# A change to a kernel

A Trainium2 kernel in Tile. Each change is traced through the code before it is run; then its result is given, and at the end why.

## The inputs

From the reference program:

~~~python
D_MODEL = 1024
BATCH = 1
SEQ = 1024
DEPTH = 1
DEC_BATCH = 1
DEC_SEQ = 1024
PAST_LEN = 128
N_MEM = 256
DA_HEADS = 4
DA_DH = D_MODEL // 16
DA_DV = 2 * DA_DH
DA_W = DA_HEADS * DA_DV
CV_W = D_MODEL // 4
CONV_K = 3
MX_HEADS = 4
MX_DH = D_MODEL // 16
MX_W = MX_HEADS * MX_DH
MIX_W = DA_W + CV_W + MX_W
QK_W = 2 * DA_HEADS * DA_DH
SPLITS = (QK_W, QK_W, DA_W, DA_W, CV_W, CV_W, CV_W, CV_W, MX_W, MX_W)
IN_W = sum(SPLITS)
ROPE_THETA = 500000.0
ROT_DIM = DA_DH // 4
Q_BLOCK = 128
ALPHA = (2 * DEPTH) ** 0.25
BETA = (8 * DEPTH) ** -0.25
LN_EPS = 1e-5
kernel_name = "hybrid_diffattn_shortconv_memxattn_encoder"
_first_inputs = setup_inputs
_narrow_inputs = setup_inputs
~~~

The reference program's inputs, by name, type and shape:

~~~text
x_prompt: float32 [1, 1024, 1024]
x_sample: float32 [1, 1024, 1024]
mem_prompt: float32 [1, 256, 1024]
mem_sample: float32 [1, 256, 1024]
in_ln_g: float32 [1024]
in_ln_b: float32 [1024]
w_in: float32 [1, 1024, 3584]
w_mem_kv: float32 [1, 1024, 512]
lam_q1: float32 [1, 64]
lam_k1: float32 [1, 64]
lam_q2: float32 [1, 64]
lam_k2: float32 [1, 64]
subln_g: float32 [1, 128]
conv_w: float32 [1, 3, 256]
w_o: float32 [1, 1024, 1024]
ln_g: float32 [1, 1024]
ln_b: float32 [1, 1024]
~~~

## The kernel

This version passes the check below. Parts that the changes do not touch are left out, as marked.

~~~python
import heapq
import math
from contextlib import ExitStack
import numpy as np
import concourse.bass as bass
import concourse.tile as tile
from concourse import mybir
from concourse.masks import make_identity
from concourse._compat import with_exitstack
F32 = mybir.dt.float32
F32R = mybir.dt.float32r
AF = mybir.ActivationFunctionType
ALU = mybir.AluOpType
AX = mybir.AxisListType
PSUM = bass.MemoryType.PSUM
DRAM = bass.MemoryType.DRAM
P = 128
D = 1024
S = 1024
HS = 512
KB = D // P
H = 4
DH = 64
NMEM = 256
ROT = 16
THETA = 500000.0
ALPHA = 2.0 ** 0.25
EPS = 1e-5
LAM_INIT = 0.8 - 0.6 * math.exp(0.0)
QSCALE = DH ** -0.5
Q0, K0, V0, G0 = 0, 512, 1024, 1536
CB, CC, CH, CG = 2048, 2304, 2560, 2816
QM, GM = 3072, 3328
MKV = 3584
X1, X2, X3 = 3000, 4200, 6200
PD = 1000
TX = (8600, 10600, 14400, 16400, 20500, 22500, 26500, 28500)
TN, TM = 2300, 4500
N0, N1 = 19700, 34000
P2 = 2000
WS = 2500, 5000
W0, W1 = 2500, 1500
LAG = 2200
FD = 800
# ... lines 45 to 50 stand in the diff
WD = 2600
SETS = (("Q", 4), ("K", 4), ("V", 4), ("G", 4), ("CB", 2), ("CC", 2), ("CH", 2), ("CG", 2),
        ("QM", 2), ("GM", 2), ("MK", 2), ("MV", 2))
TILE = {}
for _n, _c in SETS:
    for _j in range(_c):
        TILE[_n, _j] = len(TILE)
NT = len(TILE)
SWAP = list(range(8, 16)) + list(range(8)) + list(range(16, 32))
MEMORDER = (0, 2, 1, 3)
def rope_tables():
    inv = (np.float32(THETA) ** (-np.arange(0, ROT, 2, dtype=np.float32) / np.float32(ROT))).astype(np.float32)
    ang = np.arange(S, dtype=np.float32)[:, None] * inv[None, :]
    cos, sin = np.cos(ang).astype(np.float32).T, np.sin(ang).astype(np.float32).T
    out = np.zeros((P, 2, S), np.float32)
# ... lines 66 to 70 left out
class Flow:
    def __init__(self):
        self.t, self.n, self.due = 0.0, 0, []
    def pe(self, ns):
        self.t += ns
        while self.due and self.due[0][0] <= self.t:
            heapq.heappop(self.due)[2]()
    def after(self, ns, fn):
        done = []
        def once():
            if not done:
                done.append(True)
                fn()
        self.n += 1
        heapq.heappush(self.due, (self.t + ns, self.n, once))
        return once
# ... lines 87 to 91 left out
def encoder(ctx, tc, x0, x1, xt1, memt, wt, wo, cols, lam4, rope, ln_rows, y0, y1):
    nc = tc.nc
    X, Y = (x0, x1), (y0, y1)
    fl = Flow()
    after = fl.after
    ctx.enter_context(tc.manual_schedule())
    pool = ctx.enter_context(tc.tile_pool(name="sb", bufs=1))
    dram = ctx.enter_context(tc.tile_pool(name="dr", bufs=1, space=DRAM))
    psS = ctx.enter_context(tc.tile_pool(name="psS", bufs=2, space=PSUM))
# ... lines 101 to 103 left out
    BUFS = dict(wraw=2, wh=2, wl=2, kh=2, kl=2, qh=3, ql=3, vh=2, vl=2, e0=8, ev=5, gt=2, og=2, r0=4, small=16)
    def sb(shape, dt, tag, name):
        return pool.tile(shape, dt, tag=tag, name=name, bufs=BUFS.get(tag, 1))
    def bank(shape, name):
        return psX.tile(shape, F32, tag="x", name=name)
    dma = nc.sync.dma_start
    V, G, A, T = nc.vector, nc.gpsimd, nc.scalar, nc.tensor
    def hi_of(out, x, scale=1.0):
        G.tensor_scalar(out, x, scale, 1.0, op0=ALU.mult, op1=ALU.mult)
    def lo_of(out, x, hi, eng=None):
        (eng or V).tensor_tensor(out, x, hi.bitcast(F32), op=ALU.subtract)
    def flat(t, offset, ap):
        return bass.AP(tensor=t.tensor, offset=t.offset + offset, ap=ap)
    const = {}
    def constants():
        ident = const["ident"] = pool.tile([P, P], F32, name="ident")
        make_identity(nc, ident)
        ones = const["ones"] = pool.tile([P, 1], F32, name="ones")
        G.memset(ones, 1.0)
        mhalf = const["mhalf"] = pool.tile([P, 8], F32, name="mhalf")
        G.memset(mhalf, -0.5)
        ccol = const["ccol"] = pool.tile([P, 32], F32, name="ccol")
# ... lines 126 to 132 stand in the diff
        V.tensor_scalar(gain, ccol[:, 22:23], 0.5 * (1.0 - LAM_INIT), None, op0=ALU.mult)
        cwh = const["cwh"] = pool.tile([P, 2, 3], F32, name="cwh")
        V.tensor_scalar(cwh, ccol[:, 16:22].rearrange("p (j k) -> p j k", j=2), 0.5, None, op0=ALU.mult)
        lpr = sb([P, 2, DH], F32, "sq", "lpr")
        V.tensor_tensor(lpr[:, 0], lamt[:, 0], lamt[:, 1], op=ALU.mult)
        V.tensor_tensor(lpr[:, 1], lamt[:, 2], lamt[:, 3], op=ALU.mult)
        ls = pool.tile([P, 2], F32, name="ls")
        V.reduce_sum(ls, lpr, axis=AX.X)
        le = pool.tile([P, 2], F32, name="le")
        lam = pool.tile([P, 1], F32, name="lam")
        lamneg = const["lamneg"] = pool.tile([P, 1], F32, name="lamneg")
        def close():
            V.tensor_scalar(lam, le[:, 0:1], le[:, 1:2], LAM_INIT, op0=ALU.subtract, op1=ALU.add)
            V.tensor_scalar(lamneg, lam, -1.0, None, op0=ALU.mult)
        after(3000, lambda: A.activation(le, ls, AF.Exp))
        after(6000, close)
    def dt_(shape, name):
        return dram.tile(shape, F32, name=name)
    g_d = [dt_([H, P, S], f"gate{g}") for g in range(2)]
    gm_d = [dt_([2, P, S], f"gm{g}") for g in range(2)]
    km_d = dt_([2, P, 2 * NMEM], "km")
# ... lines 154 to 159 stand in the diff
    def new_hT(half):
        for k in range(KB):
            for n in "hl":
                hT[n, k, half] = sb([P, HS], F32R, f"{n}{k}_{half}", f"hT{n}{k}_{half}")
    def row_stats(g, t, xt):
        st = stats[g]
        bs = sb([P, 2, 6], F32, "small", "bs")
        for j in range(2):
            V.bn_stats(bs[:, j, :], xt[:, j * HS:(j + 1) * HS])
        mv = sb([P, 2], F32, "small", "mv")
        V.bn_aggr(mv, bs)
        nm = sb([P, 2], F32, "small", "nm")
        V.tensor_scalar(nm[:, 0:1], mv[:, 0:1], -1.0, None, op0=ALU.mult)
        V.tensor_scalar(nm[:, 1:2], mv[:, 1:2], EPS, None, op0=ALU.add)
        def finish():
            G.tensor_tensor(st[:, 1, t:t + 1], nm[:, 1:2], const["mhalf"][:, 0:1], op=ALU.pow)
            G.tensor_tensor(st[:, 0, t:t + 1], nm[:, 0:1], st[:, 1, t:t + 1], op=ALU.mult)
        after(PD, finish)
    xs = []
    def load_x(t):
        xs.append(sb([P, D], F32, ("kh", "kh", "kl", "kl", "cy", "th", "vh", "vl")[t], "x"))
        dma(xs[t], X[0][t * P:(t + 1) * P, :])
    def norm_tile(t):
        st = stats[0]
        A.activation(xs[t], xs[t], AF.Identity, bias=st[:, 0, t:t + 1], scale=st[:, 1, t:t + 1])
    def norm_transpose(half, kb):
        gcol, bcol = const["ccol"][:, 0:8], const["ccol"][:, 8:16]
        pt = psS.tile([P, S], F32, tag="s", name="pt")[:, 0:HS]
        for i in range(4):
            T.transpose(pt[:, i * P:(i + 1) * P], xs[4 * half + i][:, kb * P:(kb + 1) * P], const["ident"])
        hf = sb([P, HS], F32, "ev", "hf")
        A.activation(hf, pt, AF.Identity, bias=bcol[:, kb:kb + 1], scale=gcol[:, kb:kb + 1])
        hi_of(hT["h", kb, half], hf)
        lo_of(hT["l", kb, half], hf, hT["h", kb, half])
        fl.pe(440)
    def keep_stats():
        def turn():
            pw = bank([16, P], "pst")
            T.transpose(pw, stats[1].rearrange("p i t -> p (i t)"), const["ident"])
            rw = sb([16, P], F32, "ev", "strw")
            A.activation(rw, pw, AF.Copy)
            fl.pe(110)
            after(800, lambda: dma(st_d.rearrange("i (t c) -> (i t) c", c=P), rw))
        extra.append((fl.t, turn))
    def stats_step(t):
        x = sb([P, D], F32, "cu" if t % 2 else "cy", "xs")
        dma(x, X[1][t * P:(t + 1) * P, :])
# ... lines 207 to 211 left out
    def park_rows(half, kb):
        gcol, bcol = const["ccol"][:, 0:8], const["ccol"][:, 8:16]
        c = slice(half * HS, half * HS + HS)
        if kb == 0:
            rowsh[half] = sb([P, 2, HS], F32, "vm", "strow")
            dma(rowsh[half], flat(st_d, half * HS, [[0, P], [S, 2], [1, HS]]))
        rows, tag = rowsh[half], ("kmh", "kml")[kb % 2]
        x = sb([P, HS], F32, "ev", "xt")
        dma(x, xt1[kb * P:(kb + 1) * P, c])
# ... lines 221 to 225 left out
        def close():
            G.tensor_tensor(x, x, shift, op=ALU.add)
            hi = sb([P, HS], F32R, tag, "hhi")
            hi_of(hi, x)
            def low():
                V.tensor_tensor(x, x, hi.bitcast(F32), op=ALU.subtract)
                after(2000, lambda: dma(h_d[half][kb, 0], hi.bitcast(F32)))
                after(2000, lambda: dma(h_d[half][kb, 1], x))
            after(X3 - X2, low)
        after(X1, begin)
        after(X2, close)
    rowsh = {}
    def fetch_rows(half, gap):
        new_hT(half)
        def step(kb):
            for i, n in enumerate("hl"):
                dma(hT[n, kb, half].bitcast(F32), h_d[half][kb, i])
        for kb in range(KB):
            after(kb * gap, lambda kb=kb: step(kb))
    raws, split, parked, sets = {}, {}, {}, [0]
    def weights_load(key, c=slice(0, D)):
        if key in split:
            return
        if key in parked:
            tags = ("wh", "wl")
            if fillers.deep():
                sets[0] += 1
                tags = ("wraw", "wraw") if sets[0] % 3 == 1 else tags
            split[key] = [sb([P, D], F32R, t, "wp") for t in tags]
            for t, src in zip(split[key], parked[key]):
                dma(t.bitcast(F32), src)
            return
        if key not in raws:
            raws[key] = sb([P, D], F32, "wraw", "wraw")
        elif c.start == 0:
            return
        dma(raws[key][:, c], wt[TILE[key]][:, c])
    def weights_split(key, eng=None, parts=1):
        if key not in split:
            weights_load(key)
        if key not in split:
            raw = raws.pop(key)
            wh = sb([P, D], F32R, "wh", "wh")
            wl = sb([P, D], F32R, "wl", "wl")
            halves = [slice(i * HS, (i + 1) * HS) for i in range(2)]
            if parts > 1:
                for i, c in enumerate(halves):
                    if key[1] and i == 0:
                        A.activation(wh[:, c], raw[:, c], AF.Copy)
                    else:
                        hi_of(wh[:, c], raw[:, c])
                    lo_of(wl[:, c], raw[:, c], wh[:, c], V if key[1] and i == 0 else G)
            elif fillers.i < n_first:
                A.activation(wh, raw, AF.Copy) if fillers.i < 4 else hi_of(wh, raw)
                for c, e in zip(halves, (V, G)):
                    lo_of(wl[:, c], raw[:, c], wh[:, c], e)
            else:
                hi_of(wh, raw)
                if eng is V:
                    after(1500, lambda: lo_of(wl, raw, wh, V))
                else:
                    lo_of(wl, raw, wh, G)
            split[key] = wh, wl
            if fillers.i >= n_first - 5:
                pd = dt_([2, P, D], f"w{TILE[key]}")
                def park():
                    for d, t in zip(pd, (wh, wl)):
                        dma(d, t.bitcast(F32))
                    parked[key] = pd
                after(WP1 if fillers.i < n_first else WP, park)
    class Fillers:
# ... lines 297 to 303 stand in the diff
            return until[7] <= self.i < until[17]
        def ahead(self, i):
            out = []
            for key in self.tiles[i:]:
                if key is not None and (not out or out[-1] != key):
                    out.append(key)
                if len(out) == 3:
                    break
            return out
        def step(self):
            while not self.done() and self.items[self.i][0] == "do":
                self.items[self.i][1]()
                self.i += 1
# ... lines 317 to 324 stand in the diff
                    self.k = 0
                return True
            key = (name, j)
            if self.k == 0:
                keys = self.ahead(self.i)
                for old in [o for o in split if o not in (keys if self.deep() else keys[:2])]:
                    del split[old]
                weights_split(key)
                self.keys = keys
                self.ps = self.next_bank(f"p{name}")
            wh, wl = split[key]
            kb, ps = self.k, self.ps
            k = slice(kb * P, (kb + 1) * P)
            if name in ("MK", "MV"):
                hh, hl = memh[kb][:, 0], memh[kb][:, 1]
            else:
                hh, hl = hT["h", kb, half], hT["l", kb, half]
            T.matmul(ps, wh[:, k], hh, start=kb == 0, stop=False)
            T.matmul(ps, wh[:, k], hl, start=False, stop=False)
            T.matmul(ps, wl[:, k], hh, start=False, stop=kb == KB - 1)
            self.k += 1
            if self.k == 1:
                if self.i == 3:
                    after(2600, lambda key=self.keys[1]: weights_split(key))
                elif len(self.keys) > 1:
                    weights_split(self.keys[1], None if self.tiles[self.i] == self.tiles[self.i - 1] or self.i < n_first else V)
                if len(self.keys) > 2 and (self.keys[2] not in parked or self.deep()):
                    load = lambda key=self.keys[2]: weights_load(key)
                    load() if self.i < n_first else after(WD, load)
            if self.k == KB:
# ... lines 355 to 357 left out
            fl.pe(650)
            return True
        def next_bank(self, name):
            self.bank ^= 1
            return psF.tile([P, HS], F32, tag=f"f{self.bank}", name=name)
        def left(self):
            return sum(KB for it in self.items[self.i:] if it[0] != "do") - self.k
    def store(dst, src, ns=1500):
        after(ns, lambda: dma(dst, src))
    QT, KT = {}, {}
    def rotated(ps, half, scale, outs):
        c, r = slice(half * HS, half * HS + HS), const["rope"]
        sw = sb([P, HS], F32, "ev", "sw")
        V.stream_shuffle(sw, ps, SWAP)
        t = sb([P, HS], F32, "ev", "rt")
        V.tensor_tensor(t, ps, r[:, 0, c], op=ALU.mult)
        hi, lo = outs
        def join():
            G.tensor_tensor(sw, sw, r[:, 1, c], op=ALU.mult)
            G.tensor_tensor(t, t, sw, op=ALU.add)
            after(RD, lambda: A.activation(hi, t, AF.Copy, scale=scale))
            after(RD + 1000, lambda: V.scalar_tensor_tensor(
                lo, t, scale, hi.bitcast(F32), op0=ALU.mult, op1=ALU.subtract))
        after(1500, join)
    def evac_q(ps, j, g, half):
        QT[g, j, half] = [sb([P, HS], F32R, tag, tag) for tag in ("qh", "ql")]
# ... lines 384 to 386 left out
            KT[g, j] = [sb([P, S], F32R, tag, tag) for tag in ("kh", "kl")]
        rotated(ps, half, 1.0, [t[:, half * HS:half * HS + HS] for t in KT[g, j]])
    vhl = {}
    def evac_v(ps, j, g, half):
        s = sb([P, HS], F32, "ev", "vs")
        A.activation(s, ps, AF.Copy)
        if half == 0:
            vhl[g, j] = (sb([P, 8, P], F32R, "vh", "vh"), sb([P, 8, P], F32R, "vl", "vl"))
        vh, vl = (t[:, 4 * half:4 * half + 4, :] for t in vhl[g, j])
# ... lines 396 to 399 left out
            vt = sb([P, 4, P], F32, "ev", "vt")
# ... lines 401 to 405 left out
    def silu2(out, ps):
        th = sb([P, HS], F32, "ev", "tanh")
        A.activation(th, ps, AF.Tanh, scale=0.5)
        V.scalar_tensor_tensor(out, th, 1.0, ps, op0=ALU.add, op1=ALU.mult)
    def evac_gate(dst):
        def go(ps, j, g, half):
            s = sb([P, HS], F32, "ev", "gs")
            silu2(s, ps)
            store(dst[g][j, :, half * HS:half * HS + HS], s, 2500)
        return go
    def evac_qm(ps, j, g, half):
        if j:
            hi, lo = [sb([P, HS], F32R, tag, tag) for tag in ("qh", "ql")]
        else:
            if half == 0:
                cv["qm"] = [sb([P, S], F32R, tag, tag) for tag in ("kh", "kl")]
            hi, lo = [t[:, half * HS:half * HS + HS] for t in cv["qm"]]
        QT[g, "m", j, half] = hi, lo
        t = sb([P, HS], F32, "ev", "qms")
        A.activation(t, ps, AF.Copy, scale=QSCALE)
# ... lines 426 to 429 left out
        s = sb([P, HS], F32, "ev", "ccs")
# ... lines 431 to 450 left out
        V.tensor_tensor(y, ps, y, op=ALU.mult)
    def evac_cg(ps, j, g, half):
        s2 = sb([P, HS], F32, "ev", "s2")
# ... lines 454 to 459 left out
    memh, mraw = [], []
    def load_mem(kb):
        if kb % 2 == 0:
            mraw.append(sb([P, 2, HS], F32, ("th", "tl", "cu", "e1")[kb // 2], "mraw"))
        raw = mraw[kb // 2][:, kb % 2]
        dma(raw, memt[kb])
        memh.append([sb([P, 2, HS], F32R, "e0", "memh"), raw])
    def split_mem(kb):
        t, raw = memh[kb]
# ... lines 469 to 472 left out
        s = sb([P, HS], F32, "ev", "mks")
# ... lines 474 to 476 left out
        s = sb([P, HS], F32, "ev", "mvs")
# ... lines 478 to 482 left out
            o = sb([P, 4, P], F32, "ev", "mvo")
# ... lines 484 to 498 left out
    class Job:
        def __init__(self, g, h, half):
            self.g, self.h, self.half = g, h, half
            self.mem = h is None
            self.tiles, self.late = [], []
        def load_memory(self):
            g = self.g
            self.kraw = sb([P, 2, NMEM], F32, "ev", "kmraw")
            dma(self.kraw, km_d.rearrange("j p c -> p j c")[:, :, g * NMEM:(g + 1) * NMEM])
            self.vraw = sb([P, 2, NMEM], F32, "ev", "vmraw")
            dma(self.vraw, vm_d[2 * g:2 * g + 2].rearrange("t p c -> p t c"))
        def split_memory(self):
            kh, kl = sb([P, 2, NMEM], F32R, "kmh", "kmh"), sb([P, 2, NMEM], F32R, "kml", "kml")
            A.activation(kh, self.kraw, AF.Copy)
            v = sb([P, 8, 2, DH], F32R, "vm", "vmst")
            raw = self.vraw.rearrange("p t (h d) -> p (t h) d", d=DH)
# ... lines 515 to 521 left out
        def load_gates(self):
            self.gt = []
            for p in range(2 if self.mem else 1):
                gt = sb([P, HS], F32, "gt", "gt")
                src = gm_d[self.g][p] if self.mem else g_d[self.g][self.h]
                dma(gt, src[:, self.half * HS:self.half * HS + HS])
                self.gt.append(gt)
        def score(self, qt):
# ... lines 530 to 542 left out
            sm = sb([P, 2], F32, "small", "sm")
            mx = sb([P, 2], F32, "small", "mx")
# ... lines 545 to 548 left out
            r = sb([P, 2], F32, "small", "r")
            def combine():
                st = sb([P, 1], F32, "small", "ssum")
# ... lines 552 to 558 left out
        def score_mem(self, qt):
            ps = psS.tile([P, S], F32, tag="s", name="ps")
            kh, kl = self.k
            for j in range(2):
                qh, ql = QT[self.g, "m", j, self.half]
# ... lines 564 to 568 left out
            mx = sb([P, 4], F32, "small", "mxm")
            V.tensor_reduce(mx, ps.rearrange("p (h m) -> p h m", h=4), AX.X, ALU.max, negate=True)
            e = sb([P, S], F32, "e0", "em")
            sm = sb([P, 4], F32, "small", "smm")
# ... lines 573 to 575 left out
            r = sb([P, 4], F32, "small", "rm")
# ... lines 577 to 585 left out
        def turn(self, s):
# ... lines 587 to 594 left out
            th = sb([P, S], F32R, "th", "th")
            tl = sb([P, S], F32R, "tl", "tl")
            def halves():
# ... lines 598 to 601 left out
        def av(self, s):
            while len(self.t) > 2:
                fn = self.t[2]
                self.t = self.t[:2]
                fn()
            th, tl = self.t
            if s == 0 or self.mem:
                self.po = psO.tile([P, HS], F32, tag="o", name="po")
            for u in range(2):
# ... lines 611 to 615 left out
                else:
                    k, end = 2 * s + u, s == 3 and u == 1
                    vh, vl = vhl[self.g, self.h]
# ... lines 619 to 626 left out
        def end_mem(self, h):
            po, p, r0 = self.po, h // 2, (h % 2) * DH
            if h % 2 == 0:
                self.og = sb([P, HS], F32, "og", "ogm")
            og = self.og
            A.activation(og[r0:r0 + DH, :], po[DH:P, :], AF.Copy)
            V.tensor_tensor(og[r0:r0 + DH, :], po[0:DH, :], og[r0:r0 + DH, :], op=ALU.add)
            if h % 2 == 1:
                gt = self.gt[p]
                V.scalar_tensor_tensor(og, og, 0.5, gt, op0=ALU.mult, op1=ALU.mult)
                store(mix_d[self.g][self.half][6 + p], og)
        def end_head(self):
# ... lines 639 to 641 left out
            self.og = sb([P, HS], F32, "og", "og")
            V.scalar_tensor_tensor(self.og, po, const["gain"], self.gt[0], op0=ALU.mult, op1=ALU.mult)
            extra.append((fl.t + 5000, self.rms))
        def rms(self):
            pr = bank([P, 4], "pr")
            for i in range(4):
                T.matmul(pr[:, i:i + 1], self.sq[:, i * P:(i + 1) * P], const["ones"], start=True, stop=True)
            ms, r0 = sb([P, 4], F32, "small", "ms"), self.r0
            V.scalar_tensor_tensor(ms, pr, 1.0 / P, r0, op0=ALU.mult, op1=ALU.mult)
            rs = sb([P, 4], F32, "small", "rs")
            G.tensor_tensor(ms, ms, r0, op=ALU.mult)
            G.tensor_scalar(ms, ms, 1.0, EPS, op0=ALU.mult, op1=ALU.add)
            G.tensor_tensor(ms, ms, const["mhalf"][:, 0:4], op=ALU.pow)
            G.tensor_tensor(rs, ms, r0, op=ALU.mult)
            g, h, half, og = self.g, self.h, self.half, self.og
            rd = dram.tile([4, P], F32, name=f"rd{g}_{h}_{half}")
            def rows():
                pw = bank([4, P], "pw")
                T.transpose(pw, rs, const["ident"])
                rw = sb([4, P], F32, "sq", "rw")
                V.tensor_copy(rw, pw)
                fl.pe(110)
                after(2500, lambda: dma(rd, rw))
                after(9000, lambda: spread())
                def spread():
                    self.rb = sb([P, HS], F32, "sq", "rb")
                    dma(self.rb, flat(rd, 0, [[0, P], [1, HS]]))
                def fin():
                    G.tensor_tensor(og, og, self.rb, op=ALU.mult)
                    store(mix_d[g][half][h], og)
                after(13500, fin)
            extra.append((fl.t + 6000, rows))
            fl.pe(100)
    def job_steps(job, prev, prev2, nxt):
        out = []
        memory = nxt and nxt.mem and not job.mem
        for s in range(4):
            if not job.mem:
                out.append([lambda s=s: job.score(s)])
            else:
                out.append([lambda i=i: job.score(i) for i in (s, s + 1)] if s % 2 == 0 else [])
            if s == 0 and prev2:
                out[-1].append(lambda: prev2.av(3))
            if s and prev:
                out[-1].append(lambda s=s: prev.av(s - 1))
            if prev and s == (0 if prev.mem else 1):
                out[-1].append(lambda: after(GD, prev.load_gates))
            out += [[], [lambda s=s: prev.turn(s)] if prev else [], [], [], []]
            if s == 1 and memory:
                out[-1].append(nxt.load_memory)
            out.append([])
            if s == 2 and memory:
                out[-1].append(nxt.split_memory)
            if s == 3 and nxt and nxt.mem and job.mem:
                out[-1].append(lambda: (setattr(nxt, "k", job.k), setattr(nxt, "v", job.v)))
        return out
    def run(steps, until):
        total = fillers.left() - sum(KB for it in fillers.items[until:] if it[0] != "do")
        done = 0
        for n, step in enumerate(steps):
            for fn in step:
                fn()
            while done < total * (n + 1) // len(steps):
# ... lines 705 to 753 stand in the diff
                self.late()
            wh, wl = W[kb, n]
            for ti, (a, b) in enumerate(((self.mh, wh), (self.mh, wl), (self.ml, wh))):
                T.matmul(self.ps, a[:, kb, :], b, start=kb == 0 and ti == 0, stop=kb == KB - 1 and ti == 2)
# ... lines 758 to 794 stand in the diff
        [(0, "CG1", both), (0, last, (0,))], [(0, last, (1,))],
# ... lines 796 to 802 stand in the diff
    n_first = len(its)
    until = []
    for group in plan:
# ... lines 806 to 839 stand in the diff
    a, b = slice(0, HS), slice(HS, D)
    weights_load(("MK", 0), a)
    load_mem(0)
    weights_load(("MK", 0), b)
    for kb in range(1, KB):
        load_mem(kb)
    weights_load(("MK", 1), a)
    weights_load(("MK", 1), b)
    weights_split(("MK", 0), parts=2)
    weights_load(("MV", 0))
    load_x(0)
    constants()
    load_x(1)
    for kb in range(KB):
        split_mem(kb)
    weights_split(("MK", 1), parts=2)
# ... lines 856 to 860 left out
    for t in range(8):
        if t > 3:
            after((11500, 12000, 16800, 17000)[t - 4], lambda t=t: load_x(t))
        after(TX[t], lambda t=t: row_stats(0, t, xs[t]))
        after(TX[t] + (TN if t < 4 else TM), lambda t=t: norm_tile(t))
    after(18000, lambda: dma(const["rope"], rope))
    after(40000, small_constants)
    for kb in range(KB):
        early.append((N0 + 800 * kb, lambda kb=kb: norm_transpose(0, kb)))
    for kb in range(KB):
        early.append((N1 + 1500 * kb, lambda kb=kb: norm_transpose(1, kb)))
    while fillers.i < n_first:
        fillers.step()
        run_extra()
        while early and early[0][0] <= fl.t:
            early.pop(0)[1]()
    prev = prev2 = None
    for n, job in enumerate(jobs):
        if n == 19:
            load_wo(0, W0)
        if n < 2:
            for i in range(4):
# ... lines 883 to 888 stand in the diff
        run(job_steps(job, prev, prev2, jobs[n + 1] if n + 1 < len(jobs) else None), until[n])
        prev, prev2 = job, prev
    for s in range(4):
        prev.av(s - 1) if s else prev2.av(3)
        if s == 0:
            after(GD, prev.load_gates)
        for k in range(2):
            fillers.step()
            run_extra()
        prev.turn(s)
        for k in range(7):
# ... lines 900 to 905 stand in the diff
def kernel(x_prompt, x_sample, mem_prompt, mem_sample, in_ln_g, in_ln_b, w_in, w_mem_kv,
           lam_q1, lam_k1, lam_q2, lam_k2, subln_g, conv_w, w_o, ln_g, ln_b):
    import concourse.bacc as bacc
    from concourse.bass_utils import run_bass_kernel_spmd
    def a(v):
        return np.asarray(v)
    w = np.concatenate([a(w_in)[0], a(w_mem_kv)[0]], axis=1)
    wt = w.reshape(KB, P, NT, P).transpose(2, 1, 0, 3).reshape(NT, P, KB * P)
    memt = np.concatenate([a(mem_prompt)[0].T, a(mem_sample)[0].T], axis=1).reshape(KB, P, 2 * NMEM)
    cols = np.zeros((P, 32), np.float32)
    cols[:, 0:8] = a(in_ln_g).reshape(KB, P).T
    cols[:, 8:16] = a(in_ln_b).reshape(KB, P).T
    cols[:, 16:22] = a(conv_w)[0].reshape(3, 2, P).transpose(2, 1, 0).reshape(P, 6)
    cols[:, 22] = a(subln_g)[0]
    lam4 = np.concatenate([a(lam_q1), a(lam_k1), a(lam_q2), a(lam_k2)], axis=0)
    ln_rows = np.stack([a(in_ln_g), a(in_ln_b), a(ln_g).reshape(-1), a(ln_b).reshape(-1)])
    arrays = {
        "x0": a(x_prompt)[0], "x1": a(x_sample)[0], "xt1": a(x_sample)[0].T, "memt": memt, "wt": wt,
        "wo": a(w_o)[0], "cols": cols, "lam4": lam4, "rope": rope_tables(), "ln_rows": ln_rows,
    }
    arrays = {f"in_{n}": np.ascontiguousarray(v) for n, v in arrays.items()}
    nc = bacc.Bacc("TRN2", target_bir_lowering=False, num_devices=1, dynamic_dma_scratch_size=1024)
    args = [nc.dram_tensor(n, v.shape, mybir.dt.from_np(v.dtype), kind="ExternalInput").ap() for n, v in arrays.items()]
    args += [nc.dram_tensor(f"out_{i}", (S, D), F32, kind="ExternalOutput").ap() for i in range(2)]
# ... lines 930 to 932 left out
    return tuple(r.results[0][f"out_{i}"].reshape(1, S, D) for i in range(2))
~~~

## The check

Each version is built for the chip and then run in the instruction-level simulator with its race detector on. The run must end, and the outputs must be finite and agree with the reference within bounds. A version can fail by a data race, a semaphore race, a deadlock, NaN or inf, wrong values, a read of memory that it has not written, or a refusal by the build. The simulator fills memory that was never written with NaN and refuses most reads of bytes that still belong to an earlier tile. Tile gives a tile its slot at its first write; tiles of one tag take their slots in the order in which the code first writes them, while other ready work may be reordered; a deadlock over slots is found when the kernel is built. The race detector takes semaphore waits and drains, with what follows from them, as order. Queue order serves between TensorE's matmuls and transposes, except in the row-tile case below; on another engine it does not order a compute instruction's write after an earlier compute instruction's read, whatever the distance. It also counts as data races, when nothing orders them, two engines on one PSUM bank and 32-partition quadrant, reads included; two matmuls from different row tiles of one tiling mode into one bank and quadrant; and two Pool instructions in which different Q7 cores both read or both write the same 16 partitions, the cores being counted from each operand's start partition. A wait on an engine's compute instruction covers its earlier compute instructions. Most reads of SBUF or PSUM bytes last written under another tensor's name are refused, padding included.

## Change 1, to the kernel above

~~~diff
--- before.py
+++ after.py
@@ -45,6 +45,7 @@
 RD = 2500
 MD = 800
 XB = 2600
+RP = 162000
 WP, WP1 = 4500, 9000
 PARK, PGAP = (0, 3, 6, 9, 12, 16), 12000
 GD = 3500
@@ -126,7 +127,7 @@
         dma(ccol, cols)
         lamt = const["lamt"] = sb([P, 4, DH], F32, "gt", "lamt")
         dma(lamt, flat(lam4, 0, [[0, P], [DH, 4], [1, DH]]))
-        const["rope"] = pool.tile([P, 2, S], F32, name="ropet")
+        const["rope"] = sb([P, 2, S], F32, "rope", "ropet")
     def small_constants():
         ccol, lamt = const["ccol"], const["lamt"]
         gain = const["gain"] = pool.tile([P, 1], F32, name="gain")
@@ -154,6 +155,9 @@
     vm_d = dt_([4, P, NMEM], "vm")
     mix_d = [[dt_([KB, P, HS], f"mix{g}_{i}") for i in range(2)] for g in range(2)]
     st_d = dt_([2, S], "stat")
+    wo_d = dt_([KB, 2, 2, P, HS], "wo")
+    wt_d = dt_([4, 4, 2, P, HS], "wot")
+    r_d = [dt_([S, D], f"res{g}") for g in range(2)]
     h_d = [dt_([KB, 2, P, HS], f"h{i}") for i in range(2)]
     stats = [pool.tile([P, 2, 8], F32, name=f"st{g}") for g in range(2)]
     hT, W = {}, {}
@@ -297,7 +301,7 @@
         def __init__(self, items):
             self.items = items
             self.i = self.k = self.bank = 0
-            self.tiles = [(it[0], it[1]) if it[0] not in ("do", "out") else None for it in items]
+            self.tiles = [(it[0], it[1]) if it[0] not in ("do", "out", "pair") else None for it in items]
         def done(self):
             return self.i >= len(self.items)
         def deep(self):
@@ -317,8 +321,15 @@
             if self.done():
                 return False
             name, j, g, half = self.items[self.i]
+            if name == "pair":
+                pairs[j].step(self.k // 4, self.k % 4)
+                self.k += 1
+                if self.k == 28:
+                    self.i += 1
+                    self.k = 0
+                return True
             if name == "out":
-                outs[8 * g + j].passes(half, self.k)
+                outs[j].passes(half, self.k)
                 self.k += 1
                 if self.k == KB:
                     self.i += 1
@@ -705,49 +716,143 @@
                 fillers.step()
                 done += 1
                 run_extra()
+    def park_unit(n, x, dst):
+        hi = sb([P, HS], F32R, ("kmh", "kml")[n % 2], "whi")
+        hi_of(hi, x)
+        after(1500, lambda: V.tensor_tensor(x, x, hi.bitcast(F32), op=ALU.subtract))
+        def out():
+            dma(dst[0], hi.bitcast(F32))
+            dma(dst[1], x)
+        after(3800, out)
+    def park_wo(r):
+        def block(t, kb, n):
+            dma(t, wo[kb * P:(kb + 1) * P, n * HS:(n + 1) * HS])
+            return t
+        def new():
+            return sb([P, HS], F32, "ev", "wob")
+        xx = sb([P, 2, HS], F32, "vm", "wox")
+        b11, b12 = block(xx[:, 0], r, 0), block(xx[:, 1], r, 1)
+        def sums():
+            b22, b21, t2 = block(new(), r + 4, 1), block(new(), r + 4, 0), new()
+            def go():
+                V.tensor_tensor(b22, b22, b12, op=ALU.subtract)
+                G.tensor_tensor(b12, b12, b11, op=ALU.subtract)
+                V.tensor_tensor(t2, b22, b11, op=ALU.add)
+                V.tensor_tensor(b21, b21, t2, op=ALU.subtract)
+                for i, (x, dst) in enumerate(((b22, wt_d[2, r]), (t2, wt_d[1, r]), (b21, wt_d[3, r]),
+                                              (b12, wt_d[0, r]), (b11, wo_d[r, 0]))):
+                    after(1500 + 2200 * i, lambda i=i, x=x, dst=dst: park_unit(i, x, dst))
+            after(5000, go)
+        after(1000, sums)
+        for i, (kb, n) in enumerate(((r, 1), (r + 4, 0), (r + 4, 1))):
+            def alone(i=i, kb=kb, n=n):
+                x = block(new(), kb, n)
+                after(4000, lambda: park_unit(i + 1, x, wo_d[kb, n]))
+            after(21000 + 3500 * i, alone)
+    resid = {}
+    def park_residual(i):
+        if i == 0:
+            ag = resid["g"] = sb([P, D], F32, "vm", "ag")
+            dma(ag, flat(ln_rows, 0, [[0, P], [1, D]]))
+            resid["b"] = [sb([P, HS], F32, ("kmh", "kml")[n], "ab") for n in range(2)]
+            for n in range(2):
+                dma(resid["b"][n], flat(ln_rows, D + n * HS, [[0, P], [1, HS]]))
+            def scale():
+                for r in (ag, *resid["b"]):
+                    G.tensor_scalar(r, r, ALPHA, 1.0, op0=ALU.mult, op1=ALU.mult)
+            after(3500, scale)
+        g, t, n = i // 16, i // 2 % 8, i % 2
+        c = slice(n * HS, n * HS + HS)
+        x = sb([P, HS], F32, "ev", "xres")
+        dma(x, X[g][t * P:(t + 1) * P, c])
+        st = stats[g]
+        after(4000, lambda: A.activation(x, x, AF.Identity, bias=st[:, 0, t:t + 1], scale=st[:, 1, t:t + 1]))
+        after(5000, lambda: V.tensor_tensor(x, x, resid["g"][:, c], op=ALU.mult))
+        after(6200, lambda: G.tensor_tensor(x, x, resid["b"][n], op=ALU.add))
+        after(8500, lambda: dma(r_d[g][t * P:(t + 1) * P, c], x))
     def load_wo(n, gap):
         def step(kb):
-            raw = sb([P, HS], F32, "ev", "woraw")
-            dma(raw, wo[kb * P:(kb + 1) * P, n * HS:(n + 1) * HS])
-            wh = sb([P, HS], F32R, f"h{kb}_{n}", f"woh{kb}_{n}")
-            wl = sb([P, HS], F32R, f"l{kb}_{n}", f"wol{kb}_{n}")
-            W[kb, n] = wh, wl
-            def split():
-                hi_of(wh, raw)
-                after(1200, lambda: lo_of(wl, raw, wh))
-            after(WS[n], split)
+            W[kb, n] = [sb([P, HS], F32R, f"{s}{kb}_{n}", f"wo{s}{kb}_{n}") for s in "hl"]
+            for t, src in zip(W[kb, n], wo_d[kb, n]):
+                dma(t.bitcast(F32), src)
         for kb in range(KB):
             after(kb * gap, lambda kb=kb: step(kb))
-    W["rows"] = []
+    def load_sums(i, tags):
+        ts = [[sb([P, 2, HS], F32R, tag, "wot") for j in range(2)] for tag in tags]
+        for j in range(2):
+            for s in range(2):
+                dma(ts[s][j].bitcast(F32), wt_d[i, 2 * j:2 * j + 2, s].rearrange("r p c -> p r c"))
+        W["T", i] = [[ts[s][r // 2][:, r % 2] for s in range(2)] for r in range(4)]
     def load_rows():
-        i = len(W["rows"])
-        for tag in ("wh", "wl"):
-            r = sb([P, D], F32, tag, f"lnrow{i}")
-            dma(r, flat(ln_rows, len(W["rows"]) * D, [[0, P], [1, D]]))
-            W["rows"].append(r)
+        for name, tag, i in (("lg", "qh", 2), ("lb", "ql", 3)):
+            W[name] = [sb([P, HS], F32, tag, name) for n in range(2)]
+            for n in range(2):
+                dma(W[name][n], flat(ln_rows, i * D + n * HS, [[0, P], [1, HS]]))
+    def load_mix(g, t, tag):
+        mr = sb([P, KB, P], F32, tag, "mraw")
+        dma(mr, mix_d[g][t // 4].rearrange("k p c -> p k c")[:, :, (t % 4) * P:(t % 4 + 1) * P])
+        return mr
+    def residuals(g, p):
+        i = (4 * g + p) % 3
+        if i == 0:
+            both = sb([P, 2, D], F32, "rope", "xr")
+            xs = [both[:, 0], both[:, 1]]
+        else:
+            xs = [sb([P, D], F32, tag, "xr") for tag in (("cu", "cy"), ("e1", "vm"))[i - 1]]
+        for j, x in enumerate(xs):
+            dma(x, r_d[g][(2 * p + j) * P:(2 * p + j + 1) * P, :])
+        return xs
+    def stat_of(y, n, bs):
+        if n == 0 and bs[0] is None:
+            bs[0] = sb([P, 2, 6], F32, "small", "bso")
+        V.bn_stats(bs[0][:, n, :], y[:, n * HS:n * HS + HS])
+    def normalise(g, t, y, bs, mixed):
+        mv = sb([P, 2], F32, "small", "mvo")
+        V.bn_aggr(mv, bs)
+        ve = sb([P, 1], F32, "small", "veo")
+        G.tensor_scalar(ve, mv[:, 1:2], 1.0, EPS, op0=ALU.mult, op1=ALU.add)
+        G.tensor_tensor(ve, ve, const["mhalf"][:, 0:1], op=ALU.pow)
+        halves = [slice(n * HS, n * HS + HS) for n in range(2)]
+        def out(c):
+            dst = Y[g][t * P:(t + 1) * P, c]
+            if g == 0 and t < 4:
+                store(dst, y[:, c], 3000)
+            else:
+                A.dma_start(dst, y[:, c])
+        def centre(n, c):
+            V.scalar_tensor_tensor(y[:, c], y[:, c], mv[:, 0:1], W["lg"][n], op0=ALU.subtract, op1=ALU.mult)
+        def scale(n, c):
+            V.scalar_tensor_tensor(y[:, c], y[:, c], ve, W["lb"][n], op0=ALU.mult, op1=ALU.add)
+            out(c)
+        def close(n, c):
+            G.tensor_tensor(y[:, c], y[:, c], W["lb"][n], op=ALU.add)
+            after(2000, lambda: out(c))
+        if not mixed:
+            for n, c in enumerate(halves):
+                after(FD * n, lambda n=n, c=c: centre(n, c))
+                after(FD * (2 + n), lambda n=n, c=c: scale(n, c))
+            return
+        nb = sb([P, 1], F32, "small", "nbo")
+        G.tensor_tensor(nb, mv[:, 0:1], ve, op=ALU.mult)
+        G.tensor_scalar(nb, nb, -1.0, 1.0, op0=ALU.mult, op1=ALU.mult)
+        after(1500, lambda: A.activation(y, y, AF.Identity, bias=nb, scale=ve))
+        for n, c in enumerate(halves):
+            after(2800 + FD * n, lambda n=n, c=c: V.tensor_tensor(y[:, c], y[:, c], W["lg"][n], op=ALU.mult))
+            after(4000 + 1700 * n, lambda n=n, c=c: close(n, c))
     class Out:
         def __init__(self, g, t):
             self.g, self.t = g, t
+            self.bs = [None]
         def load(self):
-            g, t = self.g, self.t
-            self.mr = sb([P, KB, P], F32, "wraw", "mraw")
-            dma(self.mr, mix_d[g][t // 4].rearrange("k p c -> p k c")[:, :, (t % 4) * P:(t % 4 + 1) * P])
-            self.xt = sb([P, D], F32, ("kh", "kl", "cu", "cy", "e1", "kh", "e0", "e0")[t] if g == 0 else "e0", "xr")
-            dma(self.xt, X[g][t * P:(t + 1) * P, :])
+            self.mr = load_mix(self.g, self.t, "wraw")
+        def residual(self):
+            xs = residuals(self.g, self.t // 2)
+            outs[self.t].xt, outs[self.t + 1].xt = xs
         def prepare(self):
-            tags = ("e1", "kl") if (self.g, self.t) == (0, 1) else ("vh", "vl")
-            self.mh = sb([P, KB, P], F32R, tags[0], "mixh")
+            self.mh = sb([P, KB, P], F32R, "vh", "mixh")
             A.activation(self.mh, self.mr, AF.Copy)
-            self.ml = sb([P, KB, P], F32R, tags[1], "mixl")
+            self.ml = sb([P, KB, P], F32R, "vl", "mixl")
             self.late = after(1500, lambda: lo_of(self.ml, self.mr, self.mh))
-        def residual(self):
-            xt, st = self.xt, stats[self.g]
-            ag, ab = W["rows"][0:2]
-            A.activation(xt, xt, AF.Identity, bias=st[:, 0, self.t:self.t + 1], scale=st[:, 1, self.t:self.t + 1])
-            after(1000, lambda: V.tensor_tensor(xt, xt, ag, op=ALU.mult))
-            for n in range(2):
-                c = slice(n * HS, n * HS + HS)
-                after(2200 + 2000 * n, lambda c=c: G.tensor_tensor(xt[:, c], xt[:, c], ab[:, c], op=ALU.add))
         def passes(self, n, kb):
             if kb == 0:
                 self.ps = fillers.next_bank("pout")
@@ -758,37 +863,112 @@
             if kb == KB - 1:
                 c = slice(n * HS, n * HS + HS)
                 V.tensor_tensor(self.xt[:, c], self.ps, self.xt[:, c], op=ALU.add)
-                if n == 0:
-                    self.bs = sb([P, 2, 6], F32, "small", "bso")
-                V.bn_stats(self.bs[:, n, :], self.xt[:, c])
+                stat_of(self.xt, n, self.bs)
                 if n == 1:
-                    self.finish()
+                    normalise(self.g, self.t, self.xt, self.bs[0], False)
             fl.pe(650)
-        def finish(self):
-            lg, lb = W["rows"][2:4]
-            mv = sb([P, 2], F32, "small", "mvo")
-            V.bn_aggr(mv, self.bs)
-            ve = sb([P, 1], F32, "small", "veo")
-            G.tensor_scalar(ve, mv[:, 1:2], 1.0, EPS, op0=ALU.mult, op1=ALU.add)
-            G.tensor_tensor(ve, ve, const["mhalf"][:, 0:1], op=ALU.pow)
-            y = self.xt
-            def centre(c):
-                V.scalar_tensor_tensor(y[:, c], y[:, c], mv[:, 0:1], lg[:, c], op0=ALU.subtract, op1=ALU.mult)
-            def scale(c):
-                V.scalar_tensor_tensor(y[:, c], y[:, c], ve, lb[:, c], op0=ALU.mult, op1=ALU.add)
-                dst = Y[self.g][self.t * P:(self.t + 1) * P, c]
-                if self.g == 0 and self.t < 4:
-                    store(dst, y[:, c], 3000)
-                else:
-                    A.dma_start(dst, y[:, c])
-            for n in range(2):
-                c = slice(n * HS, n * HS + HS)
-                after(FD * n, lambda c=c: centre(c))
-                after(FD * (2 + n), lambda c=c: scale(c))
+    class Pair:
+        ORDER = (("A", 0, 0, None), ("S12", 1, 1, 1), ("A", 1, 0, None), ("S12", 0, 2, 0), ("S34", 0, 3, 2), ("S34", 1, 2, None),
+                 ("A22", 0, 3, 3))
+        def __init__(self, g, p):
+            self.g, self.p = g, p
+            self.bs = [None], [None]
+            self.ops = {}
+        def load(self):
+            self.mr = [load_mix(self.g, 2 * self.p + j, ("wh", "wl")[j]).rearrange("p k c -> p (k c)") for j in range(2)]
+            self.x = residuals(self.g, self.p)
+        def sums(self):
+            lo, hi = slice(0, HS), slice(HS, D)
+            m1, m2 = self.mr
+            self.s = [sb([P, HS], F32, tag, "sums") for tag in ("gt", "gt", "og", "og")]
+            s1, s2, s3, s4 = self.s
+            G.tensor_tensor(s1, m2[:, lo], m2[:, hi], op=ALU.add)
+            G.tensor_tensor(s2, s1, m1[:, lo], op=ALU.subtract)
+            def rest():
+                G.tensor_tensor(s3, m1[:, lo], m2[:, lo], op=ALU.subtract)
+                G.tensor_tensor(s4, m1[:, hi], s2, op=ALU.subtract)
+            self.rest = after(4000, rest)
+        def splits(self, name):
+            if name == "A":
+                hi, lo = sb([P, D], F32R, "wh", "ah"), sb([P, D], F32R, "wl", "al")
+                parts = [(slice(0, D), self.mr[0])]
+            elif name == "A22":
+                hi, lo = sb([P, HS], F32R, "kmh", "a2h"), sb([P, HS], F32R, "kml", "a2l")
+                parts = [(slice(0, HS), self.mr[1][:, HS:])]
+            else:
+                tags = ("wraw", "wraw") if name == "S12" else ("th", "tl")
+                hi, lo = [sb([P, D], F32R, tag, "sh") for tag in tags]
+                if name == "S34":
+                    self.rest()
+                i = 0 if name == "S12" else 2
+                parts = [(slice(j * HS, j * HS + HS), self.s[i + j]) for j in range(2)]
+            for c, x in parts:
+                A.activation(hi[:, c], x, AF.Copy)
+                lo_of(lo[:, c], x, hi[:, c])
+            self.ops[name] = hi, lo
+        def step(self, i, kk):
+            nxt = self.nxt
+            name, half, bank_, ti = self.ORDER[i]
+            if kk == 0:
+                if i == 0:
+                    self.f = [fillers.next_bank("pa"), fillers.next_bank("pb")]
+                if i == 3:
+                    s = psS.tile([P, S], F32, tag="s", name="pcd")
+                    self.f += [s[:, 0:HS], s[:, HS:S]]
+                if i == 1 and nxt:
+                    nxt.load()
+            ps = self.f[bank_]
+            b = W["T", ti][kk] if ti is not None else W[((0, 0), None, (4, 0), None, None, (4, 1))[i][0] + kk, (0, 0, 0, 0, 0, 1)[i]]
+            ah, al = [t[:, half * HS + kk * P:half * HS + (kk + 1) * P] for t in self.ops[name]]
+            first = i in (0, 1, 3, 4) and kk == 0
+            for n, (x, y) in enumerate(((ah, b[0]), (ah, b[1]), (al, b[0]))):
+                T.matmul(ps, x, y, start=first and n == 0, stop=kk == 3 and n == 2)
+            fl.pe(650)
+            if kk == 3:
+                self.after_product(i)
+        def after_product(self, i):
+            nxt, f, (x1, x2) = self.nxt, self.f, self.x
+            lo, hi = slice(0, HS), slice(HS, D)
+            if i == 0:
+                self.s1 = sb([P, HS], F32, "ev", "s1")
+                A.activation(self.s1, f[0], AF.Copy)
+            if i == 1:
+                self.u = sb([P, HS], F32, "ev", "u")
+                V.tensor_tensor(self.u, f[1], self.s1, op=ALU.add)
+                G.tensor_tensor(x1[:, hi], x1[:, hi], self.u, op=ALU.add)
+                G.tensor_tensor(x2[:, lo], x2[:, lo], self.u, op=ALU.add)
+            if i == 2:
+                V.tensor_tensor(x1[:, lo], f[0], x1[:, lo], op=ALU.add)
+                stat_of(x1, 0, self.bs[0])
+                if nxt:
+                    nxt.sums()
+                    nxt.splits("A")
+            if i == 3:
+                self.s5 = sb([P, HS], F32, "ev", "s5")
+                A.activation(self.s5, f[2], AF.Copy)
+                G.tensor_tensor(x2[:, hi], x2[:, hi], self.s5, op=ALU.add)
+                if nxt:
+                    nxt.splits("S12")
+            if i == 4:
+                w = sb([P, HS], F32, "ev", "w7")
+                V.tensor_tensor(w, f[3], self.u, op=ALU.add)
+                V.tensor_tensor(x2[:, hi], x2[:, hi], w, op=ALU.add)
+            if i == 5:
+                V.tensor_tensor(x1[:, hi], f[2], x1[:, hi], op=ALU.add)
+                stat_of(x1, 1, self.bs[0])
+                normalise(self.g, 2 * self.p, x1, self.bs[0][0], False)
+            if i == 6:
+                V.tensor_tensor(x2[:, lo], f[3], x2[:, lo], op=ALU.add)
+                stat_of(x2, 0, self.bs[1])
+                stat_of(x2, 1, self.bs[1])
+                normalise(self.g, 2 * self.p + 1, x2, self.bs[1][0], nxt is not None)
+                if nxt:
+                    nxt.splits("S34")
+                    nxt.splits("A22")
     def items(g, names, halves):
         return [(n.rstrip("0123456789"), int(n.lstrip("BCGHKMQV") or 0), g, half)
                 for n in names.split() for half in halves]
-    both, last, tail = (0, 1), "G3 QM0 QM1 GM0 GM1", "GM0 GM1 CB1 CG1"
+    both, last, ends = (0, 1), "G3 QM0 QM1 GM0 GM1", "GM0 GM1 CB1 CG1"
     plan = [
         [(0, "V0 G0", (1,)), (0, "K1", both)], [(0, "Q1 V1 CC0", both)], [(0, "G1 CH0 CB0", both)],
         [(0, "CG0 Q2 K2 V2", both)], [(0, "G2 CC1 CH1", both)], [(0, "CB1 Q3 K3 V3", both)],
@@ -796,7 +976,7 @@
         [(1, "Q0 K0 V0 G0 G1", (0,))], [(1, "G1 G0 V0 K0 Q0", (1,))],
         [(1, "K1 V1", both)], [(1, "Q1 CC0", both)], [(1, "CH0 CB0", both)], [(1, "Q2 K2 V2", both)],
         [(1, "G2 CG0", both)], [(1, "Q3 K3 V3", both)], [(1, "G3 QM0", both), (1, "QM1", (0,))],
-        [(1, "QM1", (1,)), (1, "CC1 CH1", both)], [(1, tail, (0,))], [(1, tail, (1,))],
+        [(1, "QM1", (1,)), (1, "CC1 CH1", both)], [(1, ends, (0,))], [(1, ends, (1,))],
     ]
     its = [("MK", 0, 0, 0), ("MK", 1, 0, 0), ("MV", 0, 0, 0), ("MV", 1, 0, 0)]
     its += items(0, "V0 G0 Q0 K0", (0,)) + items(0, "K0 Q0", (1,))
@@ -806,34 +986,31 @@
         for g, names, halves in group:
             its += items(g, names, halves)
         until.append(len(its))
-    outs = [Out(g, t) for g in range(2) for t in range(8)]
+    outs = [Out(0, t) for t in range(4)]
+    pairs = [Pair(0, 2), Pair(0, 3)] + [Pair(1, p) for p in range(4)]
+    for p, q in zip(pairs, pairs[1:] + [None]):
+        p.nxt = q
     def start_out():
         outs[0].load()
         outs[1].load()
+        outs[0].residual()
         after(4000, outs[0].prepare)
-    def rows_out():
-        load_rows()
-        after(3000, lambda: [G.tensor_scalar(r, r, ALPHA, 1.0, op0=ALU.mult, op1=ALU.mult) for r in W["rows"][:2]])
-        after(4000, outs[0].residual)
-    def ahead(t, what, ns=0):
-        def go():
-            for w in what.split():
-                after(ns, getattr(outs[t], w)) if ns else getattr(outs[t], w)()
-        return ("do", go)
+    def do(fn, ns=0):
+        return ("do", (lambda: after(ns, fn)) if ns else fn)
+    tail = []
+    def tail_done():
+        assert tail, "the sums' buffers are not free yet"
     n_last = len(its) - 1
-    its[n_last:] = [("do", rows_out), its[n_last], ("do", load_rows), ("do", outs[1].prepare), ("do", lambda: load_wo(1, W1))]
-    its[n_last - 1:n_last - 1] = [("do", lambda: after(1500, start_out))]
+    its[n_last + 1:] = [do(outs[1].prepare), do(lambda: load_wo(1, W1)), do(lambda: load_sums(2, ("kh", "kl")))]
+    its[n_last - 1:n_last - 1] = [do(start_out, 1500)]
     until[-1] = len(its)
-    its += [ahead(2, "load"), ("out", 0, 0, 0), ahead(1, "residual"), ahead(2, "prepare", P2), ("out", 1, 0, 0), ahead(2, "residual"),
-            ahead(3, "load"), ("out", 2, 0, 0), ("out", 0, 0, 1), ahead(3, "prepare residual"), ahead(4, "load"),
-            ("out", 1, 0, 1), ("out", 2, 0, 1)]
-    for t in range(3, 16):
-        its += [("out", t % 8, t // 8, 0)]
-        if t < 15:
-            its += [ahead(t + 1, "prepare residual")]
-        if t < 14:
-            its += [ahead(t + 2, "load")]
-        its += [("out", t % 8, t // 8, 1)]
+    its += [do(outs[2].load), ("out", 0, 0, 0), do(outs[2].prepare, P2), do(outs[2].residual), ("out", 1, 0, 0), do(load_rows),
+            ("out", 2, 0, 0), ("out", 0, 0, 1), do(outs[3].load), ("out", 1, 0, 1), do(outs[3].prepare), do(pairs[0].load),
+            ("out", 2, 0, 1), do(tail_done), ("out", 3, 0, 0), do(lambda: load_sums(1, ("e0", "e0"))), do(lambda: load_sums(0, ("e0", "e0"))),
+            do(pairs[0].sums), do(lambda: pairs[0].splits("A"), 3000), do(lambda: pairs[0].splits("S12"), 4500),
+            do(lambda: pairs[0].splits("S34"), 6000), do(lambda: pairs[0].splits("A22"), 7000),
+            ("out", 3, 0, 1), do(lambda: load_sums(3, ("vh", "vl")))]
+    its += [("pair", i, 0, 0) for i in range(len(pairs))]
     fillers = Fillers(its)
     early = []
     jobs = [Job(g, h, half) for g in range(2) for h in (0, 1, 2, 3, None) for half in range(2)]
@@ -883,6 +1060,11 @@
                 after(1000 + 8000 * i, lambda t=4 * n + i: stats_step(t))
         if n in (7, 8):
             fetch_rows(n - 7, 2500)
+        if n == 11:
+            for r in range(4):
+                after(6000 + 38000 * r, lambda r=r: park_wo(r))
+            for i in range(32):
+                after(RP + 3000 * i, lambda i=i: park_residual(i))
         if 2 <= n <= 6:
             for i in range(PARK[n - 2], PARK[n - 1]):
                 after(1500 + PGAP * (i - PARK[n - 2]), lambda i=i: park_rows(i // KB, i % KB))
@@ -900,6 +1082,7 @@
             fillers.step()
             run_extra()
     prev.av(3)
+    tail.append(True)
     while not fillers.done():
         fillers.step()
     fl.flush()
~~~

### Trace

1. The hunks in order.
 - `RP = 162000`: a start time.
 - `const["rope"]` moves to tag `rope`, [P,2,S].
 - New DRAM tiles `wo_d`, `wt_d`, `r_d`.
 - `Fillers`: "pair" items of 28 steps; "out" indexes `outs[j]`.
 - `park_unit`, `park_wo`, `park_residual`: tags `kmh`, `kml`, `vm`, `ev`.
 - `load_wo` reads `wo_d`; `load_sums` fills `e0`, `kh`/`kl`, `vh`/`vl`; `load_rows` uses `qh`, `ql`.
 - `Out`: `prepare` always uses `vh`/`vl`; residuals come from `r_d`, in `rope`, `cu`/`cy` or `e1`/`vm`.
 - `Pair`: seven products over PSUM tags `f0`, `f1` and one `s` tile.
 - The tail's item list, the job 11 schedule and `tail.append(True)`.

2. Is the seven-product algebra right?
 - `park_wo` computes b22-b12 into `wt_d[2]`, b12-b11 into `wt_d[0]`, t2 = b22-b12+b11 into `wt_d[1]` and b21-t2 into `wt_d[3]`.
 - `sums` gives s1=A21+A22, s2=s1-A11, s3=A11-A21, s4=A12-s2.
 - i=0 is A11·B11 in f[0]; i=2 adds A12·B21, giving C11.
 - i=1 is s2·t2, so `u` is P1+P6. i=3 is P5 and i=5 adds s4·B22 on it; with `u` that is C12.
 - i=4 is P7; x2 hi gets u+P5+P7, which is C22. i=6 adds A22·(b21-t2) to P7; with u that is C21.
 - The index expression at i=5 gives W[4+kk,1], B22. The algebra closes.

3. Does splitting an accumulation with a read between break the sum? `first = i in (0, 1, 3, 4) and kk == 0` gives one start per bank: f[0], f[1], then each half of `pcd`. [P,1024] fp32 is 4096 bytes, so `s[:, 0:HS]` and `s[:, HS:S]` are two banks of 2 KiB. i=2 has no start and accumulates on i=0. The Trainium skill's PSUM page says that a matmul without `first_mm` adds where the bit is set, that `last_mm` has no observable effect, and that a synchronised mid-group read is allowed. Tile orders the ScalarE copy of f[0] before the writes of i=2. By that page, closed for the chip.

4. Who writes `wo_d`, `wt_d`, `r_d` before their reads? Job 11 schedules `park_wo(r)` at 6000+38000r. The last write for r=3 is near 120000+28000+4000+3800 = 155800 after job 11 begins, below RP = 162000, so `vm`, `kmh` and `kml` pass from weights to `ag`/`ab` in order. All 8×2 `wo_d` blocks are covered: (r,0) as b11, then (r,1), (r+4,0), (r+4,1). The 32 residual units cover g=i//16, t=i//2%8, n=i%2, and end near 162000+93000+8500 = 263500. `split_memory` next takes `vm` in job 17, six jobs later; each job holds four or more filler items of 8×650 ns plus scores. The exact total cannot be formed, as score timings are left out; nothing printed shows an overlap.

5. Does the rope tag's reuse read stale bytes? `residuals(0,0)` gives i=0, tag `rope`, [P,2,D], the same size as [P,2,S]. Its first write is a DMA issued after start_out, when the Q and K rotations of group 1 are already emitted. It has one slot, next wanted by pair (0,3), after outs 0 and 1 are stored. Closed.

6. Does `tail_done` assert? From `("out", 0, 0, 0)` to `("out", 2, 0, 1)` stand six items of 8 steps, 48 steps. The closing loop makes 4×(2+7) = 36 printed steps before `tail.append(True)`. Closed.

7. The `vh`/`vl` slots. `BUFS` has `vh=2, vl=2` and the diff leaves it alone. The old `prepare` had `tags = ("e1", "kl") if (self.g, self.t) == (0, 1) else ("vh", "vl")`; the new one has `sb([P, KB, P], F32R, "vh", "mixh")` for every tile. Are there ever three live?
 - `start_out` schedules `outs[0].prepare`: first slot, once its earlier V tile's reads are done.
 - `do(outs[1].prepare)`, after the last weight item: second slot.
 - Then: `("out", 0, 0, 0), do(outs[2].prepare, P2), ..., ("out", 1, 0, 0), do(load_rows), ("out", 2, 0, 0), ("out", 0, 0, 1)`.
 - `outs[2].prepare` is the third `vh` tile. Its first write, `A.activation(self.mh, self.mr, AF.Copy)`, needs the slot of `outs[0].mh`.

8. When is `outs[0].mh` released? Its last readers are `passes(0, kb)` and `passes(1, kb)`, each with `a[:, kb, :]` as the stationary operand. The second set belongs to `("out", 0, 0, 1)`, written after `("out", 2, 0, 0)`. Out 2's half 0 reads `outs[2].mh`. So the ScalarE copy into `outs[2].mh` waits for out 0's half 1; that stands on the TensorE queue behind out 2's half 0; and that waits for the copy. Slot 2 does not help: `outs[1].mh` is read by `("out", 1, 0, 1)`, later still.

9. Could the matmuls of out 0, half 1 move ahead? The kernel enters `tc.manual_schedule()`, and its `after` timing places instructions in written order. The skill states that MATMULs start and complete in program order. Their PSUM tags alternate, f0 and f1, so the bank alone would not forbid an exchange, but nothing printed makes one. In the old code `outs[1]` sat in `e1`/`kl`, leaving two `vh` slots for outs 0 and 2, with out 3 prepared after out 0's half 1. That third place is gone.

10. Other slots, briefly. `wraw` for `outs[2].mr` needs only `outs[0]`'s split, emitted earlier. `load_sums(2)` takes two `kh` and two `kl` after all scores are emitted; `load_sums(1)` and `(0)` take eight `e0` after `tail_done`. These close. New operands are legal: GpSimd touches only SBUF tiles, and PSUM is read by VectorE or ScalarE, one PSUM input each.

11. Weighing: algebra, parking order and, for the chip, PSUM groups close. The cycle of steps 7 and 8 depends on no timing, only on the written order and two slots per tag. The forecast is a slot deadlock found when the kernel is built.

Verdict before the run: it deadlocks (chance of passing: 7 in 100).

### Result

The version deadlocked.

~~~text
DeadlockException: Deadlock detected!
Tile rt_7741 (needed by I-7742, InstTensorTensor from kernel.py::384) is waiting for a slot of tag 'ev' of pool 'sb' (bufs=5); all of that tag's slots are held by rt_7688, sw_7739, xres_7649, xres_7690, xres_7716.
Tile pt_7804 (needed by I-7805, InstMatmult from kernel.py::604) is waiting for a slot of tag 's' of pool 'psS' (bufs=2); all of that tag's slots are held by ps_7745, ps_7746.
If the tiles on a line above must be live at the same time, raise bufs= for their tag or give some of them another tag.
  line 1113, in kernel: with tile.TileContext(nc) as tc:
~~~

## Why change 1 failed

Another version passed the same check. Against the failing version (the hunks that bear on the fault; 3 others are left out):

~~~diff
--- before.py
+++ after.py
@@ -305,7 +305,7 @@
         def done(self):
             return self.i >= len(self.items)
         def deep(self):
-            return until[7] <= self.i < until[17]
+            return until[7] <= self.i < until[9]
         def ahead(self, i):
             out = []
             for key in self.tiles[i:]:
@@ -761,15 +762,16 @@
                 for r in (ag, *resid["b"]):
                     G.tensor_scalar(r, r, ALPHA, 1.0, op0=ALU.mult, op1=ALU.mult)
             after(3500, scale)
-        g, t, n = i // 16, i // 2 % 8, i % 2
-        c = slice(n * HS, n * HS + HS)
-        x = sb([P, HS], F32, "ev", "xres")
-        dma(x, X[g][t * P:(t + 1) * P, c])
+        g, t = i // 8, i % 8
+        x = sb([P, D], F32, "wraw", "xres")
+        dma(x, X[g][t * P:(t + 1) * P, :])
         st = stats[g]
         after(4000, lambda: A.activation(x, x, AF.Identity, bias=st[:, 0, t:t + 1], scale=st[:, 1, t:t + 1]))
-        after(5000, lambda: V.tensor_tensor(x, x, resid["g"][:, c], op=ALU.mult))
-        after(6200, lambda: G.tensor_tensor(x, x, resid["b"][n], op=ALU.add))
-        after(8500, lambda: dma(r_d[g][t * P:(t + 1) * P, c], x))
+        after(5500, lambda: V.tensor_tensor(x, x, resid["g"], op=ALU.mult))
+        for n in range(2):
+            c = slice(n * HS, n * HS + HS)
+            after(7000, lambda n=n, c=c: G.tensor_tensor(x[:, c], x[:, c], resid["b"][n], op=ALU.add))
+        after(10500, lambda: dma(r_d[g][t * P:(t + 1) * P, :], x))
     def load_wo(n, gap):
         def step(kb):
             W[kb, n] = [sb([P, HS], F32R, f"{s}{kb}_{n}", f"wo{s}{kb}_{n}") for s in "hl"]
@@ -1063,8 +1066,8 @@
         if n == 11:
             for r in range(4):
                 after(6000 + 38000 * r, lambda r=r: park_wo(r))
-            for i in range(32):
-                after(RP + 3000 * i, lambda i=i: park_residual(i))
+            for i in range(16):
+                after(RP + 6000 * i, lambda i=i: park_residual(i))
         if 2 <= n <= 6:
             for i in range(PARK[n - 2], PARK[n - 1]):
                 after(1500 + PGAP * (i - PARK[n - 2]), lambda i=i: park_rows(i // KB, i % KB))
~~~

The message reports slots of tag `ev` (`BUFS` has `ev=5`). Five are held: `xres_7649`, `xres_7690`, `xres_7716`, `rt_7688` and `sw_7739`; `rt_7741` waits for a sixth.

`park_residual` starts every 3000 ns and takes `x = sb([P, HS], F32, "ev", "xres")`, whose last use is written 8500 ns later. Three are therefore live together. `rotated` takes `sw`, then `rt`, and its `rt` lives until `lo`, written at 1500 + `RD` 2500 + 1000 = 5000 ns. With an earlier `rt` still live, `sw` takes the fifth slot and the new `rt` finds none.

`rt`'s first write is VectorE's `V.tensor_tensor(t, ps, ...)`. The `lo` that frees `rt_7688` is also on VectorE; if it is written later and VectorE keeps that order, it waits behind. The residual chains likewise need later instructions: for the two newer tiles likely VectorE's multiply, for the oldest only its GpSimd add or its store, since its multiply (5000 ns) is due before the third unit starts (6000 ns). The `s` line, `pt_7804`, is likely a consequence.

The repair moves `xres` to `wraw` as [P,D], 16 units 6000 ns apart with 10500 ns lives, so two fit `wraw=2`. It ends `deep()` at `until[9]`, so parked weights no longer take `wraw` there. That cures it.

The deciding rule, that a tile takes its slot at its first write and tags have fixed slots, comes from the check's text and the message.

On a chip. The build stops while the instructions are being ordered, so no program exists and nothing reaches a chip.

The trace in hindsight. The outcome was right but by a wrong cause: steps 7 and 8 blame tag `vh`, while the message names `ev` and `s`.

Step 11's "parking order ... close" is false: `park_residual` keeps three `ev` slots live (8500 over 3000) beside `rotated`'s `sw` and two `rt`, six wanted of five. Step 4 counted the same times (155800 and 263500 recount right) but asked only about `vm`, `kmh`, `kml` and DRAM; step 10 left `ev` out.

The `vh` cycle is consistent with the written order, but no run shows it alone. The passing version lacks it: in a hunk not printed here, tile 1 uses `("wh", "wl")`. Step 9's claim of written order for `manual_schedule()` is a guess. The result leaves step 3's split PSUM groups unsettled; the passing version adds `skip_group_check`, also in a hunk not printed here.

To carry over. When a change adds timed work on a shared tag, divide each new tile's life by its start interval and add the tiles that existing code, here `rotated`, holds of that tag at once, before comparing with `bufs`.
